# A change to a kernel

A Trainium2 kernel in Tile. Each change is traced through the code before it is run; then its result is given, and at the end why.

## The inputs

From the reference program:

~~~python
D_MODEL = 1024
BATCH = 1
SEQ = 256
DEPTH = 2
GRID_W = 64
CTX_LEN = 256
CHUNK = 128
A_GROUP_DIM = 128
A_GROUPS = D_MODEL // A_GROUP_DIM
D_A = A_GROUPS * A_GROUP_DIM
R_HEADS = 4
R_QK_DIM = D_MODEL // 8
R_V_DIM = D_MODEL // 4
D_RQK = R_HEADS * R_QK_DIM
D_RV = R_HEADS * R_V_DIM
D_IN = 2 * D_A + 2 * D_RQK + 2 * D_RV + 2 * D_MODEL
KV_START = 2 * D_A + D_RQK
KV_END = KV_START + D_RQK + D_RV
ROPE_BASE = 10000.0
MOE_GROUPS = 4
EXPERTS_PER_GROUP = 8
N_EXPERTS = MOE_GROUPS * EXPERTS_PER_GROUP
TOP_K = 2
EXPERT_FF = D_MODEL // 2
MOE_BLOCK = 128
EPS = 1e-6
kernel_name = 'hybrid_sgu_retention_hmoe_dit'
_drawn_inputs = setup_inputs
def setup_inputs(seed: int = 0) -> dict:
    key = jax.random.key(seed)
    ks = jax.random.split(key, 24)
    f32 = jnp.float32
    d = D_MODEL
    def nrm(k, shape, s):
        return jax.random.normal(k, shape, f32) * s
    base_logit = jnp.log(2.0 ** (5.0 + jnp.arange(R_HEADS, dtype=f32)) - 1.0)
    return {
        'x': nrm(ks[0], (BATCH, SEQ, d), 1.0),
        'c': nrm(ks[1], (BATCH, d), 1.0),
        'ctx': nrm(ks[2], (BATCH, CTX_LEN, d), 1.0),
        'c_ctx': nrm(ks[3], (d,), 1.0),
        'w_ada': nrm(ks[4], (DEPTH, d, 6 * d), 0.5 * d ** -0.5),
        'b_ada': nrm(ks[5], (DEPTH, 6 * d), 0.02),
        'g_mix': 1.0 + nrm(ks[6], (DEPTH, d), 0.02),
        'g_ffn': 1.0 + nrm(ks[7], (DEPTH, d), 0.02),
        'w_in': nrm(ks[8], (DEPTH, d, D_IN), d ** -0.5),
        'w_s': nrm(ks[9], (DEPTH, A_GROUPS, CHUNK, CHUNK), CHUNK ** -0.5),
        'b_s': 1.0 + nrm(ks[10], (DEPTH, A_GROUPS, CHUNK), 0.02),
        'g_sgu': 1.0 + nrm(ks[11], (DEPTH, D_A), 0.02),
        'decay_logit': base_logit + nrm(ks[12], (DEPTH, 2, R_HEADS), 0.1),
        'w_pa': nrm(ks[13], (DEPTH, D_A, d), D_A ** -0.5),
        'w_pb': nrm(ks[14], (DEPTH, D_RV, d), D_RV ** -0.5),
        'w_out': nrm(ks[15], (DEPTH, d, d), d ** -0.5),
        'w_group': nrm(ks[16], (DEPTH, d, MOE_GROUPS), d ** -0.5),
        'b_group': nrm(ks[17], (DEPTH, MOE_GROUPS), 0.01),
        'w_erouter': nrm(ks[18], (DEPTH, d, N_EXPERTS), d ** -0.5),
        'b_erouter': nrm(ks[19], (DEPTH, N_EXPERTS), 0.01),
        'w1': nrm(ks[20], (DEPTH, N_EXPERTS, d, EXPERT_FF), d ** -0.5),
        'w3': nrm(ks[21], (DEPTH, N_EXPERTS, d, EXPERT_FF), d ** -0.5),
        'w2': nrm(ks[22], (DEPTH, N_EXPERTS, EXPERT_FF, d), EXPERT_FF ** -0.5),
        'g_final': 1.0 + nrm(ks[23], (d,), 0.02),
    }
def setup_inputs(seed=0):
    import zlib
    import numpy as np
    out = dict(_drawn_inputs(seed))
    spreads = {}
    factors = {'g_mix': 4.774,
     'g_ffn': 3.173,
     'b_s': 5.356,
     'g_sgu': 8.0,
     'b_group': 8.0,
     'b_erouter': 6.847,
     'g_final': 2.905}
    for name, (base, spread) in spreads.items():
        noise = np.random.default_rng([zlib.crc32(name.encode()), seed]).standard_normal(out[name].shape)
        drawn = base * np.exp(spread * noise) if base else spread * noise
        out[name] = jnp.asarray(drawn.astype(out[name].dtype))
    for name, factor in factors.items():
        out[name] = (out[name] * factor).astype(out[name].dtype)
    return out
~~~

## The kernel

This version passes the check below. Parts that the changes do not touch are left out, as marked.

~~~python
import math
from contextlib import ExitStack
import numpy as np
import concourse.bass as bass
import concourse.tile as tile
from concourse import mybir
from concourse.masks import make_identity
from concourse._compat import with_exitstack
F32 = mybir.dt.float32
F32R = mybir.dt.float32r
BF16 = mybir.dt.bfloat16
I32 = mybir.dt.int32
# ... lines 13 to 17 left out
P = 128
D = 1024
KD = D // P
NX = 256
NTOK = 512
# ... lines 23 to 26 left out
EXPERTS = 32
# ... lines 28 to 32 left out
EPS = 1e-6
# ... lines 34 to 49 left out
):
    nc = tc.nc
    depth = w_in.shape[0]
    V, S, G, T = nc.vector, nc.scalar, nc.gpsimd, nc.tensor
    const = ctx.enter_context(tc.tile_pool(name="const", bufs=1))
# ... lines 55 to 59 left out
    ps = ctx.enter_context(tc.tile_pool(name="ps", bufs=8, space=PSUM))
    dr = ctx.enter_context(tc.tile_pool(name="dr", bufs=1, space=DRAM))
    ctx.enter_context(tc.manual_schedule(engines={mybir.EngineType.PE, mybir.EngineType.SP}))
# ... lines 63 to 66 left out
    def bank():
        return ps.tile([P, 512], F32, tag="mm", name=nm("mm"))
    def t2t(shape=(P, 512), dt=F32):
        return t2.tile(list(shape), dt, tag="t2", name=nm("t2"))
    def a4t(shape=(P, D), dt=F32):
        return a4.tile(list(shape), dt, tag="a4", name=nm("a4"))
    def u4t(shape=(P, D), dt=F32):
        return u4.tile(list(shape), dt, tag="u4", name=nm("u4"))
    def small(shape, dt=F32, tag=None, bufs=2):
        return sm.tile(list(shape), dt, tag=tag, name=nm(tag), bufs=bufs)
# ... lines 77 to 80 left out
    crow = t2t((2 * KD, P))
    grow = t2t((4 * KD, P))
    xs = []
    for t in range(4):
        xt = u4t()
        src = x_d[0, t * P:(t + 1) * P] if t < 2 else ctx_d[0, (t - 2) * P:(t - 1) * P]
        nc.sync.dma_start(xt, src)
        xs.append(xt)
        if t == 0:
            nc.sync.dma_start(crow[0:KD], c_d.rearrange("o (k p) -> (o k) p", p=P))
        elif t == 1:
# ... lines 92 to 94 left out
    ident = const.tile([P, P], F32, name="ident")
    make_identity(nc, ident)
    iota = const.tile([P, P], F32, name="iota")
    G.iota(iota, pattern=[[1, P]], base=0, channel_multiplier=0, allow_small_or_imprecise_dtypes=True)
    after_p = t2t((P, P))
    G.iota(after_p, pattern=[[1, P]], base=0, channel_multiplier=-1, allow_small_or_imprecise_dtypes=True)
    upper = const.tile([P, P], BF16, name="upper")
    V.tensor_scalar(out=upper, in0=after_p, scalar1=0.0, scalar2=None, op0=ALU.is_gt)
# ... lines 103 to 109 left out
    ada_d = [dr.tile([2, 6 * D], F32, name=f"ada{l}") for l in range(depth)]
    dec = const.tile([P, 16], F32, name="dec")
    ENG3 = {mybir.EngineType.DVE, mybir.EngineType.Activation, mybir.EngineType.Pool}
    start = ExitStack()
    start.enter_context(tc.manual_schedule(engines=ENG3))
    S.activation(first_silu, mhalf, AF.Silu)
    cst = const.tile([P, KD, 2], F32, name="cst")
    cst32 = u4t((P, KD, 32))
    V.memset(cst32, 0.0)
    gcol = const.tile([P, 4, KD], F32, name="gcol")
    biases = [t2t((P, 256)) for _ in range(2)]
    for b in biases:
        G.memset(b, 0.0)
    def rows_turned():
        S.activation(crow, crow, AF.Silu)
        tp = bank()
        T.transpose(tp[:, 0:2 * KD], crow, ident[0:2 * KD, 0:2 * KD])
        V.tensor_copy(cst32[:, :, 0:2], tp[:, 0:2 * KD].rearrange("p (i k) -> p k i", i=2))
        V.tensor_copy(cst, cst32[:, :, 0:2])
        tp = bank()
        T.transpose(tp[:, 0:4 * KD], grow, ident[0:4 * KD, 0:4 * KD])
# ... lines 131 to 134 left out
    def log_decay():
        lt = t2t((P, 3, 16))
        ax, yy, acc = lt[:, 0], lt[:, 1], lt[:, 2]
        V.tensor_scalar(out=ax, in0=dec, scalar1=-1.0, scalar2=None, op0=ALU.mult)
        V.tensor_tensor(out=ax, in0=ax, in1=dec, op=ALU.min)
        S.activation(yy, ax, AF.Exp)
        V.tensor_scalar(out=ax, in0=yy, scalar1=2.0, scalar2=None, op0=ALU.add)
        V.reciprocal(ax, ax)
        V.tensor_tensor(out=yy, in0=yy, in1=ax, op=ALU.mult)
        V.tensor_tensor(out=ax, in0=yy, in1=yy, op=ALU.mult)
# ... lines 145 to 148 left out
        V.tensor_tensor(out=acc, in0=acc, in1=yy, op=ALU.mult)
        V.tensor_scalar(out=ax, in0=dec, scalar1=0.0, scalar2=None, op0=ALU.min)
        V.scalar_tensor_tensor(out=lgf, in0=acc, scalar=-2.0, in1=ax, op0=ALU.mult, op1=ALU.add)
        V.tensor_scalar(out=lgs[:, 0], in0=lg[:, :, 1], scalar1=-1.0, scalar2=None, op0=ALU.mult)
        V.tensor_scalar(out=lgs[:, 1], in0=lg[:, :, 0], scalar1=float(NX), scalar2=None, op0=ALU.mult)
        V.tensor_scalar(out=lgs[:, 2], in0=lg[:, :, 1], scalar1=float(NX), scalar2=None, op0=ALU.mult)
    def rsqrt(dst, src):
        n = src.shape[-1]
        G.tensor_tensor(out=dst, in0=src, in1=mhalf[:, 0:n], op=ALU.pow)
    def rms_of(ss):
        V.tensor_scalar(out=ss, in0=ss, scalar1=1.0 / D, scalar2=EPS, op0=ALU.mult, op1=ALU.add)
        rs = small([P, 1], tag="rs", bufs=4)
        rsqrt(rs, ss)
        return rs
    def rms_scale(xt):
        junk = t2t((P, D), BF16)
        ss = small([P, 1], tag="ss", bufs=4)
        S.activation(junk, xt, AF.Square, accum_out=ss)
        return rms_of(ss)
    low_by = [V]
    def split_w(raw, shape=(P, 4, 256), view=None):
# ... lines 170 to 172 left out
        S.activation(hi, rv, AF.Copy)
        low_by[0].tensor_tensor(out=lo, in0=rv, in1=hi.bitcast(F32), op=ALU.subtract)
        return hi, lo
    between = ExitStack()
# ... lines 177 to 182 left out
            deferred.pop(0)[1]()
        if background and ticks[0] % (2 if layer[0] else 8):
            background.pop(0)()
    def defer(n, fn):
        deferred.append((ticks[0] + n, fn))
        deferred.sort(key=lambda d: d[0])
# ... lines 189 to 194 stand in the diff
        nc.sync.dma_start(raw, src[kh * 512:(kh + 1) * 512, c0:c0 + 256].rearrange("(k p) n -> p k n", p=P))
        return (lambda: split_w(raw)) if later else split_w(raw)
    def piece_qk(l, h, kh):
        raw = wp.tile([P, 4, 2, P], F32, tag="raw", name=nm("raw"))
        for i, c0 in enumerate((Q0, K0)):
            nc.sync.dma_start(raw[:, :, i], w_in[l, kh * 512:(kh + 1) * 512, c0 + h * DK:c0 + (h + 1) * DK].rearrange("(k p) n -> p k n", p=P))
        hi, lo = split_w(raw, (P, 8, 2, 64), raw.rearrange("p k i (f e) -> p (k i) e f", e=2))
        return (hi.rearrange("p (k i) e f -> p k (i e f)", i=2), lo.rearrange("p (k i) e f -> p k (i e f)", i=2))
    def mm3(out, sh, sl, mh, ml, first, last):
        T.matmul(out, lhsT=sh, rhs=mh, start=first, stop=False)
        T.matmul(out, lhsT=sh, rhs=ml, start=False, stop=False)
        return T.matmul(out, lhsT=sl, rhs=mh, start=False, stop=last)
    coming, ready, taken, layer, units = [], [], [0], [0], []
    def pump(n):
        l = layer[0]
        for _ in range(n):
            j = len(units)
            if j == EXPERTS * 12:
# ... lines 213 to 217 left out
            if 8 <= j < 8 + AHEAD[l] or (tag == "a4" and j < EXPERTS * 12 - 36):
                tl = a4t((P, 2, 512))
            elif tag and tag != "a4" and j < EXPERTS * 12 - 12:
                tl = wp.tile([P, 2, 512], F32, tag=tag, name=nm(tag))
            else:
                tl = u4t((P, 2, 512))
# ... lines 224 to 229 left out
            units.append(tl)
    def fill(n):
        while len(ready) < n and coming:
            ready.append(coming.pop(0)())
    def take():
        fill(3)
        taken[0] += 1
        pump(PRE[layer[0]][0].get(taken[0] - 1, 0))
        return ready.pop(0)
    def feat_major(jobs):
        os_ = [bank() for _ in jobs]
        for kh in range(2):
            wt = take()
            for o, (f, act, t0, t1) in zip(os_, jobs):
                for k in range(4):
                    ah, al = act[kh * 4 + k]
                    i = mm3(o[:, 0:t1 - t0], wt[0][:, k, f * P:(f + 1) * P], wt[1][:, k, f * P:(f + 1) * P],
                            ah[:, t0:t1], al[:, t0:t1], kh == 0 and k == 0, kh == 1 and k == 3)
            tick()
        return os_, i
    def tok_half(jobs, os_, kh, alone=False, between=None):
        wt = take()
        for o, (act, t0) in zip(os_, jobs):
            for k in range(4):
                ah, al = act[kh * 4 + k]
                i = mm3(o, ah[:, t0:t0 + P], al[:, t0:t0 + P], wt[0][:, k], wt[1][:, k], (kh == 0 or alone) and k == 0, (kh == 1 or alone) and k == 3)
            if between:
                between()
        return i
    def tok_major(jobs):
        os_ = [bank()[:, 0:256] for _ in jobs]
# ... lines 261 to 264 left out
    def split_act(dst_hi, dst_lo, src, eng=None):
        S.activation(dst_hi, src, AF.Copy)
        (eng or G).tensor_tensor(out=dst_lo, in0=src, in1=dst_hi.bitcast(F32), op=ALU.subtract)
    def ada_bias(l, v):
        b = t2t((P, 256))
        G.memset(b, 0.0)
        nc.sync.dma_start(b[0:P:32, :], b_ada[l, v * D:(v + 1) * D].rearrange("(j n) -> j n", j=4))
        return b
    raws, nexts = [], []
    def ada_raw(l, v, k, alloc=u4t):
        raw = alloc((P, 4, 256))
        nc.sync.dma_start(raw, w_ada[l, k * P:(k + 1) * P, v * D:(v + 1) * D].rearrange("p (j n) -> p j n", j=4))
        return raw
    HALF = D // 2
    def ada_first_bias(c):
        b = biases[c]
        for i in range(2):
            for v in range(2):
                nc.sync.dma_start(b[64 * v + i:64 * v + 64:32, :],
                                  b_ada[0, v * D + c * HALF:v * D + (c + 1) * HALF].rearrange("(j n) -> j n", j=2))
    def ada_first(c):
        o = bank()
        units_ = []
        def load():
            k = len(units_)
            raw = u4t((P, 2, HALF))
            nc.sync.dma_start(raw, w_ada[0, k * P:(k + 1) * P, 0:2 * D].rearrange("p (v n) -> p v n", v=2)[:, :, c * HALF:(c + 1) * HALF])
            units_.append(raw)
        def step(k):
            for v in range(2):
                for j in range(2):
                    g = 32 * (2 * v + j)
                    T.matmul(o[g:g + 32, 0:256], lhsT=cst32[:, k, :], rhs=units_[k][:, v, j * 256:(j + 1) * 256], start=(k == 0),
                             stop=(k == KD - 1), tile_position=(0, g))
        def finish(b):
            r = t2t((P, 256))
            V.tensor_tensor(out=r, in0=o[:, 0:256], in1=b, op=ALU.add)
            o2 = bank()
            for c_ in range(2):
                T.transpose(o2[:, c_ * P:(c_ + 1) * P], r[:, c_ * P:(c_ + 1) * P], ident)
# ... lines 305 to 391 left out
        for hh in range(2):
# ... lines 393 to 421 left out
    def plan(l):
        va_order = [(pc, kh) for pc in range(4) for kh in range(2)]
        if l == 0:
            va_order.sort(key=lambda a: (a[0] >= HEAD, a[1] if a[0] < HEAD else a[0], a[0] if a[0] < HEAD else a[1]))
        for kh, src, cols in ([(kh, w_in, VA0 + pc * 256) for pc, kh in va_order]
                              + [(kh, w_in, U0 + pc * 256) for pc in range(4) for kh in range(2)]
                              + [(kh, w, c0 + pc * 256) for pc in range(4) for w, c0 in ((w_in, GA0), (w_pa, 0)) for kh in range(2)]):
            coming.append(lambda kh=kh, src=src, cols=cols: piece(src[l], cols, kh))
        for h in range(HEADS):
            coming.extend([lambda kh=kh, h=h: piece_qk(l, h, kh) for kh in range(2)])
            coming.extend([lambda kh=kh, c=c: piece(w_in[l], c, kh) for c in (V0 + h * DV, GR0 + h * DV) for kh in range(2)])
        coming.extend([lambda kh=kh, c=c: piece(w_in[l], GB0 + c * 256, kh) for c in range(4) for kh in range(2)])
        coming.extend([lambda kh=kh, c=c: piece(w_pb[l], c * 256, kh) for c in range(4) for kh in range(2)])
        coming.extend([lambda kh=kh, c=c: out_piece(l, c, kh) for c in range(4) for kh in range(2)])
    plan(0)
    for l in range(depth):
        last = l == depth - 1
        layer[0], taken[0] = l, 0
        units.clear()
        nt = 2 if last else 4
# ... lines 442 to 444 left out
        def normed(ts):
            r = []
            for t in ts:
                rs = rms_scale(xs[t])
                xx = xs[t]
# ... lines 450 to 487 left out
                        (G if w[2] == "G" else V).tensor_tensor(out=lo_, in0=h, in1=hi.bitcast(F32), op=ALU.subtract)
        if not last:
            xx = normed(range(2))
# ... lines 491 to 591 left out
        for pc in range(4):
# ... lines 593 to 599 left out
            else:
                os_, _ = tok_major(tj)
# ... lines 602 to 609 left out
        V.tensor_scalar(out=vr[:, 0:nt], in0=mv[:, 0:nt, 1], scalar1=EPS, scalar2=None, op0=ALU.add)
# ... lines 611 to 623 left out
        for pc in range(4):
            os_, _ = feat_major(fj)
# ... lines 626 to 645 left out
        for pc in range(4):
# ... lines 647 to 650 left out
            os_, _ = feat_major(fj)
# ... lines 652 to 656 left out
            os_, _ = feat_major([(f, yT, 0, nq) for f in range(2)])
# ... lines 658 to 665 left out
        for h in range(HEADS):
# ... lines 667 to 675 left out
            os_, _ = feat_major(qkj)
# ... lines 677 to 709 left out
            def values(scs=scs, yb=yb, vh=vh, vl=vl, gr=gr):
                st = small([P, 4, 6], tag="ost")
                mv = small([P, 4, 2], tag="omv")
                rs = small([P, 4], tag="ors")
# ... lines 714 to 737 left out
            os_, _ = tok_major(kvj)
# ... lines 739 to 741 left out
            os_, _ = tok_major(tj)
# ... lines 743 to 758 left out
        for _ in range(ns):
# ... lines 760 to 762 left out
        routing = ExitStack()
        routing.enter_context(tc.manual_schedule(engines=ENG3))
# ... lines 765 to 775 left out
        res = []
        for t in range(nt):
            if l == 0:
                rt = u4t()
# ... lines 780 to 782 left out
            res.append(rt)
        split = nt == 4
        h2 = [u4t() for _ in range(nt)]
# ... lines 786 to 788 left out
        oh = small([P, 4, 2, EXPERTS], tag="oh", bufs=1)
        ohs = small([P, 4, EXPERTS], BF16, tag="ohs", bufs=1)
# ... lines 791 to 793 left out
        def residual(pc, ts, os_, ms):
            cs = slice(pc * 256, (pc + 1) * 256)
            for t, o in zip(ts, os_):
                V.tensor_tensor(out=o, in0=o, in1=ms[t // 2][:, 0], op=ALU.mult)
            for t, o in zip(ts, os_):
                V.tensor_tensor(out=res[t][:, cs], in0=res[t][:, cs], in1=o, op=ALU.add)
            for t, o in zip(ts, os_):
                (G if pc < 3 else V).tensor_tensor(out=h2[t][:, cs], in0=res[t][:, cs], in1=ms[t // 2][:, 1], op=ALU.mult)
            for t, o in zip(ts, os_):
                S.activation(o, res[t][:, cs], AF.Square, accum_out=ssq[:, t, pc:pc + 1])
        def turned(pc, ts):
            o = bank()
            for j, t in enumerate(ts):
                for f in range(2):
                    T.transpose(o[:, (2 * j + f) * P:(2 * j + f + 1) * P], h2[t][:, pc * 256 + f * P:pc * 256 + (f + 1) * P], ident)
            r = t2t()
            n = 2 * len(ts) * P
            S.activation(r[:, 0:n], o[:, 0:n], AF.Copy)
            return r
        def logits(pc, ts, r, o):
            for j, t in enumerate(ts):
                for f in range(2):
                    T.matmul(o[:, t * 36:(t + 1) * 36], lhsT=r[:, (2 * j + f) * P:(2 * j + f + 1) * P], rhs=wr[:, 2 * pc + f],
                             start=(f == 0), stop=(f == 1))
        def route_piece(pc):
            rs_ = [turned(pc, (2 * i, 2 * i + 1)) for i in range(ns)]
            def rest():
                o = bank()
# ... lines 822 to 829 left out
        for pc in range(3):
            os_, _ = tok_major([(mT[t // 2], t % 2 * P) for t in range(nt)])
# ... lines 832 to 834 left out
        wts = [take() for _ in range(2)]
        sh2 = []
        for i in range(ns):
            tl = u4t()
            nc.sync.dma_start(tl, ada_d[l][i, 3 * D:4 * D].partition_broadcast(P))
            sh2.append(tl)
        pump(PRE[l][1])
        def out_tile(t, amid=None):
            o = bank()
# ... lines 844 to 851 left out
        def final(t):
            V.tensor_reduce(out=rs4[:, t:t + 1], in_=ssq[:, t], axis=X, op=ALU.add)
            V.tensor_scalar(out=rs4[:, t:t + 1], in0=rs4[:, t:t + 1], scalar1=1.0 / D, scalar2=EPS, op0=ALU.mult, op1=ALU.add)
            rsqrt(rs4[:, t:t + 1], rs4[:, t:t + 1])
        def scaled(t):
            S.activation(h2[t], h2[t], AF.Copy, scale=rs4[:, t:t + 1])
            G.tensor_tensor(out=h2[t], in0=h2[t], in1=sh2[t // 2], op=ALU.add)
        def first_part(t):
            h2h[t] = u4t((P, D), F32R)
            S.activation(h2h[t], h2[t], AF.Copy)
        def second_part(t, eng):
            h2l[t] = u4t((P, D), F32R)
            eng.tensor_tensor(out=h2l[t], in0=h2[t], in1=h2h[t].bitcast(F32), op=ALU.subtract)
# ... lines 865 to 867 left out
        lob = bank()
# ... lines 869 to 875 left out
        for op in ("o0 r o1 R t0 o2 l0 t1 s0 O3 l2 t3 s1 l3" if nt == 4 else "o0 r t0 o1 R l0 t1 l1").split():
# ... lines 877 to 879 left out
            elif op == "R":
                rest()
            elif op[0] == "o":
                gate_c = out_tile(t)
            elif op[0] == "O":
                gate_c = out_tile(t, {2: lambda: last_logits(1), 5: lambda: last_turned(2)})
            elif op[0] == "t":
                last_turned(t)
            elif op[0] == "s":
# ... lines 889 to 894 stand in the diff
        if split:
            for t in range(nt):
                first_part(t)
            second_part(0, G)
        lrv, lobv = lr[:, 0:nt], lob[:, 0:nt * 36].rearrange("p (t e) -> p t e", e=36)
        V.tensor_tensor(out=lobv, in0=lobv, in1=lrv, op=ALU.add)
        V.tensor_tensor(out=lobv, in0=lobv, in1=rs4[:, 0:nt, None].to_broadcast([P, nt, 36]), op=ALU.mult)
        V.tensor_tensor(out=lo[:, 0:nt, 0:36].rearrange("p (s t) e -> p s t e", t=2), in0=lobv.rearrange("p (s t) e -> p s t e", t=2),
                        in1=rc[:, 0:ns, None, :].to_broadcast([P, ns, 2, 36]), op=ALU.add)
# ... lines 904 to 914 left out
        V.tensor_tensor(out=goh, in0=iota[:, None, 0:GROUPS].to_broadcast([P, nt, GROUPS]),
                        in1=gf.to_broadcast([P, nt, GROUPS]), op=ALU.is_equal)
        V.tensor_scalar(out=goh, in0=goh, scalar1=-LOW, scalar2=LOW, op0=ALU.mult, op1=ALU.add)
        ein = lr[:, :, 0:EXPERTS]
        V.tensor_tensor(out=ein[:, 0:nt].rearrange("p t (g e) -> p t g e", g=GROUPS),
                        in0=lo[:, 0:nt, 0:32].rearrange("p t (g e) -> p t g e", g=GROUPS),
                        in1=goh[:, :, :, None].to_broadcast([P, nt, GROUPS, PER_GROUP]), op=ALU.add)
# ... lines 922 to 928 left out
        ohp = lob[:, 320:320 + nt * EXPERTS].rearrange("p (t e) -> p t e", e=EXPERTS)
        for j, dst in ((1, ohp), (0, oh[:, 0:nt, 0])):
            V.tensor_tensor(out=dst, in0=iota[:, None, 0:EXPERTS].to_broadcast([P, nt, EXPERTS]),
                            in1=efp[:, :, j:j + 1].to_broadcast([P, nt, EXPERTS]), op=ALU.is_equal)
        V.tensor_tensor(out=ohs[:, 0:nt], in0=ohp, in1=oh[:, 0:nt, 0], op=ALU.add)
        pp = bank()
        for t in range(nt):
            for s in range(t + 1):
                T.matmul(pp[:, t * EXPERTS:(t + 1) * EXPERTS], lhsT=ones_bf if s < t else upper, rhs=ohs[:, s],
                         start=(s == 0), stop=(s == t))
# ... lines 939 to 944 stand in the diff
        where = lr[:, :, 0:EXPERTS]
        def slots(e0, n, pm, src, ts):
            V.tensor_tensor(out=pm[:, ts, 0:n * CAP].rearrange("p t (e s) -> p t e s", e=n),
                            in0=iota[:, None, None, 1:CAP + 1].to_broadcast([P, ts.stop - ts.start, n, CAP]),
                            in1=src[:, ts, e0:e0 + n, None].to_broadcast([P, ts.stop - ts.start, n, CAP]), op=ALU.is_equal)
        if split:
            pm = a4t((P, 4, 256), F32R)
            slots(0, 4, pm, far, slice(0, 2))
            slots(0, 4, pm, far, slice(2, 4))
            for t in range(1, nt):
                second_part(t, V)
        else:
            pm = t2t((P, 4, P), F32R)
            slots(0, 2, pm, far, slice(0, nt))
        V.tensor_copy(where[:, 0:nt], far)
        negm = small([P, 4, 1], tag="negm", bufs=1)
        V.tensor_scalar(out=negm[:, 0:nt], in0=gm[:, 0:nt, 0:1], scalar1=-1.0, scalar2=None, op0=ALU.mult)
# ... lines 962 to 964 left out
        V.tensor_tensor(out=dex[:, 0:nt], in0=em[:, 0:nt, 1:2], in1=em[:, 0:nt, 0:1], op=ALU.subtract)
        for t in range(nt):
            S.activation(ge, lo[:, t, 32:32 + GROUPS], AF.Exp, bias=negm[:, t], accum_out=gs[:, t])
# ... lines 968 to 972 left out
        def place(base, n, dst):
            for t in range(nt):
                V.tensor_scalar(out=dst[:, t, 0:n], in0=iota[:, 0:n], scalar1=base[:, 2 * t:2 * t + 1], scalar2=None, op0=ALU.is_equal)
                V.scalar_tensor_tensor(out=dst[:, t, 0:n], in0=iota[:, 0:n], scalar=base[:, 2 * t + 1:2 * t + 2], in1=dst[:, t, 0:n].bitcast(F32),
                                       op0=ALU.is_equal, op1=ALU.add)
        def dispatch_some(pm, n, xg, hh, o=None, ks=range(4)):
            o = o or bank()
            for k in ks:
                for t in range(nt):
                    T.matmul(o[:, k * n:(k + 1) * n], lhsT=h2[t].rearrange("t (a p j) -> t a j p", p=P, j=2)[:, hh * 2 + k // 2, k % 2], rhs=pm[:, t, 0:n].bitcast(F32),
                             start=(t == 0), stop=(t == nt - 1))
            if ks[-1] == 3:
                S.activation(xg[:, hh * 4:hh * 4 + 4, 0:n], o[:, 0:4 * n].rearrange("p (k n) -> p k n", k=4), AF.Copy)
            return o
        def gather(pm, n, hh, o=None, ts=range(nt)):
            o = o or bank()
            for t in ts:
                for part in range(2):
                    T.matmul(o[0:n, :], lhsT=pm[:, t, 0:n], rhs=(h2l if part else h2h)[t][:, hh * 512:(hh + 1) * 512],
                             start=(t == 0 and part == 0), stop=(t == nt - 1 and part == 1))
            return o
        def gathered(o, n):
            y = t2t()
            V.tensor_copy(y[0:n], o[0:n])
            return y
        def spread(y, n, xg, hh):
            o = bank()
            for k in range(4):
                T.transpose(o[:, k * n:(k + 1) * n], y[0:n].rearrange("n (a p j) -> n a j p", p=P, j=2)[:, k // 2, k % 2], ident[0:n, 0:n])
            S.activation(xg[:, hh * 4:hh * 4 + 4, 0:n], o[:, 0:4 * n].rearrange("p (k n) -> p k n", k=4), AF.Copy)
        def dispatch(pm, n, xg, hh):
            if split:
# ... lines 1005 to 1007 left out
        def places(base, n):
            pm = t2t((P, 4, P), F32R)
            place(base, n, pm)
            return pm
        def quad_places(q):
            pm = a4t((P, 4, 256), F32R)
            slots(4 * q, 4, pm, where, slice(0, nt))
            return pm
        def quad_tiles():
            return [a4t((P, 4, 256)) for _ in range(2)]
        def quad_block(pm, xq, k, held):
            if k % 2 == 0:
                held.append(bank())
            o = held[-1]
            for t in range(nt):
                for part in range(2):
                    T.matmul(o[:, k % 2 * 256:(k % 2 + 1) * 256],
                             lhsT=(h2l if part else h2h)[t].rearrange("t (a p j) -> t a j p", p=P, j=2)[:, k // 2, k % 2], rhs=pm[:, t],
                             start=(t == 0 and part == 0), stop=(t == nt - 1 and part == 1))
            if k % 2:
                S.activation(xq[k // 4][:, k % 4 - 1:k % 4 + 1], o.rearrange("p (k n) -> p k n", k=2), AF.Copy)
        def pair_places(pr):
            pm = t2t((P, 4, P), F32R)
            slots(2 * pr, 2, pm, where, slice(0, nt))
            return pm
        def combine_parts(pm, n, w, pt=None):
            o = bank()
            for t in range(nt):
                T.transpose(o[0:n, t * P:(t + 1) * P], pm[:, t, 0:n].bitcast(F32), ident)
            pt = t2t((P, NTOK), F32R) if pt is None else pt
            S.activation(pt[0:n, 0:nq], o[0:n, 0:nq], AF.Copy)
            m = n // CAP
            o = bank()
            for t in range(nt):
                T.matmul(o[0:n, 0:2 * m], lhsT=pm[:, t, 0:n], rhs=w(t), start=(t == 0), stop=(t == nt - 1))
            sw = small([P, 2], tag="sw", bufs=3)
            for e2 in range(m):
                for n2 in range(2):
                    V.tensor_reduce(out=sw[n2 * 64:(n2 + 1) * 64, e2:e2 + 1], in_=o[e2 * 64:(e2 + 1) * 64, 2 * e2:2 * e2 + 2], axis=X, op=ALU.add)
            return pt, sw
        def expert(xg, s0, wa, wb, wc, mid=None, after_in=None, after_turn=None, banks=1):
            o = bank()
            for k in range(KD):
# ... lines 1051 to 1053 left out
                for h, w in ((0, wb), (1, wa)):
                    T.matmul(o[h * 64:(h + 1) * 64, :], lhsT=x[:, s0:s0 + 64], rhs=w(k), start=(k == 0), stop=(k == KD - 1),
                             tile_position=(0, 64 * h))
            hh = t2t()
# ... lines 1058 to 1061 left out
            o = bank()
            for s in range(4):
                T.transpose(o[:, s * 64:(s + 1) * 64], hh[0:64, s * P:(s + 1) * P], ident[0:64, 0:64])
            hTt = t2t((P, 4, 64))
            S.activation(hTt, o[:, 0:256].rearrange("p (s n) -> p s n", s=4), AF.Copy)
            if after_turn:
                after_turn()
            o = [bank() for _ in range(banks)]
            for s in range(4):
                for n in range(2):
                    T.matmul(o[n % banks][n * 64:(n + 1) * 64, :], lhsT=hTt[:, s], rhs=wc(s)[:, n * 512:(n + 1) * 512],
                             start=(s == 0), stop=(s == 3), tile_position=(0, 64 * n))
            return [o[n % banks][n * 64:(n + 1) * 64, :] for n in range(2)]
        def weighted(o, e2, sw, ys):
            for n in range(2):
                src, w = o[n], sw[n * 64:(n + 1) * 64, e2:e2 + 1]
                dh, dl = (ys[n][e2 * 64:(e2 + 1) * 64, part] for part in range(2))
                S.activation(dh, src, AF.Copy, scale=w)
                V.scalar_tensor_tensor(out=dl, in0=src, scalar=w, in1=dh.bitcast(F32), op0=ALU.mult, op1=ALU.subtract)
        g2 = []
        def collected(pt, ys, n, t, hh):
            o = bank()
            for part in range(2):
                T.matmul(o, lhsT=pt[0:n, t * P:(t + 1) * P], rhs=ys[hh][0:n, part], start=(part == 0), stop=(part == 1))
            return o
        def gated(o, t, hh, eng):
            hs = slice(hh * 512, (hh + 1) * 512)
# ... lines 1089 to 1098 stand in the diff
            for part in range(2):
                for k in range(4):
                    for t in range(nt):
                        T.matmul(held0[k // 2][:, k % 2 * 256:(k % 2 + 1) * 256],
                                 lhsT=(h2l if part else h2h)[t].rearrange("t (a p j) -> t a j p", p=P, j=2)[:, k // 2, k % 2], rhs=pm[:, t],
                                 start=(k % 2 == 0 and t == 0 and part == 0), stop=(k % 2 == 1 and t == nt - 1 and part == 1))
            for k in range(0, 4, 2):
                S.activation(xg[0][0][:, k:k + 2], held0[k // 2].rearrange("p (k n) -> p k n", k=2), AF.Copy)
# ... lines 1107 to 1109 left out
        wm = lo[:, :, 0:EXPERTS]
        wml = small([P, 4, EXPERTS, 2], F32R, tag="wml", bufs=1)
# ... lines 1112 to 1114 left out
        def weights():
# ... lines 1116 to 1121 left out
            wt_ = t2t((P, 4, EXPERTS))
            for j in range(2):
                V.tensor_tensor(out=(wt_ if j else wm)[:, 0:nt], in0=oh[:, 0:nt, j],
                                in1=wgt[:, 0:nt, j:j + 1].to_broadcast([P, nt, EXPERTS]), op=ALU.mult)
            V.tensor_tensor(out=wm[:, 0:nt], in0=wm[:, 0:nt], in1=wt_[:, 0:nt], op=ALU.add)
            S.activation(wml[:, 0:nt, :, 0], wm[:, 0:nt], AF.Copy)
            V.tensor_tensor(out=wml[:, 0:nt, :, 1], in0=wm[:, 0:nt], in1=wml[:, 0:nt, :, 0].bitcast(F32), op=ALU.subtract)
            V.tensor_copy(cn, pc_[:, 0:EXPERTS])
        cn = small([P, EXPERTS], tag="cn", bufs=1)
        def blocks():
            ov, oe, zero, os2 = (a for a in [t2t((P, 4, EXPERTS))] for a in (a[:, 0], a[:, 1], a[:, 2], a[:, 3]))
# ... lines 1133 to 1139 left out
            sel = t2t((P, 4, 2, EXPERTS))
# ... lines 1141 to 1148 left out
            V.tensor_tensor(out=selv, in0=ohv, in1=os2[:, None, :].to_broadcast([P, W, EXPERTS]), op=ALU.mult)
# ... lines 1150 to 1157 left out
            V.scalar_tensor_tensor(out=blk[:, 0:W], in0=ost[:, 0:W], scalar=float(EXPERTS - 1), in1=mq[:, 0:W], op0=ALU.add, op1=ALU.add)
# ... lines 1159 to 1162 left out
            le = t2t((P, 16, EXPERTS))
            V.tensor_tensor(out=le, in0=iota[:, 0:16, None].to_broadcast([P, 16, EXPERTS]), in1=oe[:, None, :].to_broadcast([P, 16, EXPERTS]), op=ALU.is_ge)
            V.tensor_reduce(out=bend, in_=le, axis=X, op=ALU.add)
            V.tensor_copy(novi, oe[:, EXPERTS - 1:EXPERTS])
        def weights_of(pr):
            return lambda t: wml[:, t, 2 * pr:2 * pr + 2].rearrange("p e s -> p (e s)")
        todo, parts, pms = None, [None] * 17, [pm] + [None] * 16
        def slots_of(pr):
            return pms[pr // 2][:, :, pr % 2 * P:(pr % 2 + 1) * P] if split else pms[pr]
        def parts_of(pr):
            parts[pr] = combine_parts(slots_of(pr), P, weights_of(pr), a4t((P, NTOK), F32R) if pr == EXPERTS // 2 - 1 else None)
        held = []
# ... lines 1175 to 1177 left out
        for e in range(EXPERTS):
            pr, e2 = divmod(e, 2)
            q, e4 = divmod(e, 4)
            more = pr + 1 < EXPERTS // 2
            more4 = split and q + 1 < EXPERTS // 4
            half = []
            def rest_of_pair():
                dispatch(pms[0], P, xg[0], 1)
                weights()
            def rest_of_quad():
                for k in (6, 7):
                    quad_block(pms[0], xg[0], k, held0)
# ... lines 1190 to 1197 stand in the diff
                    if more4 and e4 == 1:
                        blocks_of(q + 1, (0, 1))
                    elif more4 and e4 == 3:
                        parts_of(pr + 1)
                        blocks_of(q + 1, (4,))
                elif more:
                    if xg[1] is None:
                        xg[1] = a4t((P, KD, P))
# ... lines 1206 to 1212 stand in the diff
                        row_everywhere(g2[0])
                if split:
                    if e4 == 0:
# ... lines 1216 to 1230 stand in the diff
                    if last:
                        nc.sync.dma_start(tl[0:1], ada_d[l][i:i + 1, 5 * D:6 * D])
                    else:
                        nc.sync.dma_start(tl, ada_d[l][i, 5 * D:6 * D].partition_broadcast(P))
                    g2.append(tl)
            pump(12 * (e + 3) - len(units))
            fs = expert_weights(e)
            units[12 * e:12 * e + 12] = [None] * 12
            if e2 == 0 and more and not split:
                pms[pr + 1] = pair_places(pr + 1)
# ... lines 1241 to 1246 stand in the diff
                ys = [a4t((P, 2, 512), F32R) for _ in range(2)]
            weighted(o, e2, parts[pr][1], ys)
# ... lines 1249 to 1257 stand in the diff
        with tc.If(nov > 0):
            with tc.For_i(0, nov, 1):
                oneh = small([P, 16], tag="oneh", bufs=1)
                V.tensor_scalar(out=oneh, in0=iota[:, 0:16], scalar1=cntr, scalar2=None, op0=ALU.is_equal)
                pick = small([P, 16], tag="pick", bufs=1)
                cur = small([P, 2], tag="cur", bufs=1)
# ... lines 1264 to 1268 left out
                V.tensor_scalar(out=sb, in0=cntr, scalar1=float(CAP), scalar2=float(EXPERTS * CAP), op0=ALU.mult, op1=ALU.add)
# ... lines 1270 to 1275 left out
                wo = t2t((P, 5, EXPERTS))
                we = wo[:, 4:5]
                V.tensor_scalar(out=we[:, 0], in0=iota[:, 0:EXPERTS], scalar1=cur[:, 0:1], scalar2=None, op0=ALU.is_equal)
                V.tensor_tensor(out=wo[:, 0:nt], in0=wm[:, 0:nt], in1=we.to_broadcast([P, nt, EXPERTS]), op=ALU.mult)
# ... lines 1280 to 1282 left out
                S.activation(wcl[:, 0:nt, 0], wc_[:, 0:nt], AF.Copy)
                V.tensor_tensor(out=wcl[:, 0:nt, 1], in0=wc_[:, 0:nt], in1=wcl[:, 0:nt, 0].bitcast(F32), op=ALU.subtract)
                po, so = combine_parts(pm, CAP, lambda t: wcl[:, t])
                ev = nc.values_load(cure[0:1, 0:1], engines=(mybir.EngineType.SP,), min_val=0, max_val=EXPERTS - 1)
                fs = []
                for wd, m in ((w1, KD), (w3, KD), (w2, 4)):
# ... lines 1289 to 1292 left out
                    for i in range(4):
                        tl = u4t((P, q, 1024 // q))
                        nc.sync.dma_start(tl, src[:, i])
                        tls.append(tl)
                    fs.append(lambda k, tls=tls, q=q: tls[k // q][:, k % q])
                o = expert(xo, 0, fs[0], fs[1], fs[2])
                yo = [u4t((P, 2, 512), F32R) for _ in range(2)]
# ... lines 1300 to 1347 stand in the diff
        'w_pa', 'w_pb', 'w_out', 'w_group', 'b_group', 'w_erouter', 'b_erouter', 'w1', 'w3', 'w2', 'g_final']
def _rotary_table():
    n_freq = DK // 4
    inv = (np.float32(10000.0) ** (-np.arange(n_freq, dtype=np.float32) / np.float32(n_freq))).astype(np.float32)
    rows = NX // GRID_W
    row = np.repeat(np.arange(rows, dtype=np.float32), GRID_W)
    col = np.tile(np.arange(GRID_W, dtype=np.float32), rows)
    ang = np.concatenate([row[:, None] * inv, col[:, None] * inv], axis=-1).T
    co, si = np.cos(ang), np.sin(ang)
    return np.stack([np.concatenate([co, co]), np.concatenate([si, -si])], axis=1).astype(np.float32)
def kernel(**inputs):
# ... lines 1359 to 1362 left out
    for name in _INS + ['rotary']:
        a = _rotary_table() if name == 'rotary' else np.ascontiguousarray(inputs[name])
        arrays[f"in_{name}_dram"] = a
        args.append(nc.dram_tensor(f"in_{name}_dram", a.shape, mybir.dt.from_np(a.dtype), kind="ExternalInput").ap())
    args.append(nc.dram_tensor("out_0_dram", (1, NX, D), F32, kind="ExternalOutput").ap())
# ... lines 1368 to 1371 left out
~~~

## The check

Each version is built for the chip and then run in the instruction-level simulator with its race detector on. The run must end, and the outputs must be finite and agree with the reference within bounds. A version can fail by a data race, a semaphore race, a deadlock, NaN or inf, wrong values, a read of memory that it has not written, or a refusal by the build. The simulator fills memory that was never written with NaN and refuses most reads of bytes that still belong to an earlier tile. Tile gives a tile its slot at its first write; tiles of one tag take their slots in the order in which the code first writes them, while other ready work may be reordered; a deadlock over slots is found when the kernel is built.

## Change 1, to the kernel above

~~~diff
--- before.py
+++ after.py
@@ -189,6 +189,10 @@
     def flush():
         while deferred:
             deferred.pop(0)[1]()
+    def keep_busy(n):
+        o = bank()
+        for _ in range(n):
+            T.matmul(o[:, 0:P], lhsT=ident, rhs=iota, start=True, stop=True)
     later = []
     def piece(src, c0, kh):
         raw = wp.tile([P, 4, 256], F32, tag="raw", name=nm("raw"))
@@ -889,6 +893,8 @@
                 scaled_at_once(t)
             else:
                 last_logits(t)
+        if last:
+            keep_busy(15)
         for t in range(nt - 2, nt):
             scaled(t)
         pump(PRE[l][2])
@@ -939,6 +945,8 @@
         pc_ = bank()
         for t in range(nt):
             T.matmul(pc_[:, 0:EXPERTS], lhsT=ones_bf, rhs=ohs[:, t], start=(t == 0), stop=(t == nt - 1))
+        if last:
+            keep_busy(3)
         far = lob[:, 0:nt * EXPERTS].rearrange("p (t e) -> p t e", e=EXPERTS)
         V.scalar_tensor_tensor(out=far, in0=pp[:, 0:nt * EXPERTS].rearrange("p (t e) -> p t e", e=EXPERTS), scalar=1.0, in1=ohs[:, 0:nt],
                                op0=ALU.add, op1=ALU.mult)
@@ -1089,10 +1097,9 @@
             y = t2t()
             V.tensor_tensor(out=y, in0=o, in1=g2[t // 2][:, hs], op=ALU.mult)
             eng.tensor_tensor(out=res[t][:, hs], in0=res[t][:, hs], in1=y, op=ALU.add)
-        def collect(pt, ys, n, eng):
-            for t in range(nt):
-                for hh in range(2):
-                    gated(collected(pt, ys, n, t, hh), t, hh, eng)
+        def collect(pt, ys, n, eng, which=slice(None)):
+            for t, hh in [(t, hh) for t in range(nt) for hh in range(2)][which]:
+                gated(collected(pt, ys, n, t, hh), t, hh, eng)
         if split:
             xg = [quad_tiles(), None]
             held0 = [bank() for _ in range(2)]
@@ -1190,8 +1197,12 @@
                 weights()
             mids = {2: lambda: [quad_block(pms[0], xg[0], k, held0) for k in (4, 5)], 3: rest_of_quad} if split else {4: rest_of_pair}
             def after_in(e=e, pr=pr, e2=e2, q=q, e4=e4, half=half, todo=todo, more=more, more4=more4):
-                if e2 == 0 and todo:
+                if split and q == EXPERTS // 4 - 1:
+                    collect(*todo, P, G, (slice(0, 3), slice(3, 6), slice(0, 3), slice(4, 7))[e4])
+                elif e2 == 0 and todo:
                     collect(*todo, P, G)
+                if last and e == EXPERTS - 1:
+                    keep_busy(5)
                 if e == 0:
                     parts_of(0)
                 if split:
@@ -1206,7 +1217,7 @@
                     if e2:
                         parts_of(pr + 1)
                     half.append(dispatch_some(pms[pr + 1], P, xg[(pr + 1) % 2], e2, None, range(2)))
-            def after_turn(e=e, pr=pr, e2=e2, q=q, e4=e4, half=half, more=more, more4=more4):
+            def after_turn(e=e, pr=pr, e2=e2, q=q, e4=e4, half=half, todo=todo, more=more, more4=more4):
                 if e == 1:
                     blocks()
                     if last:
@@ -1216,15 +1227,12 @@
                         parts_of(pr + 1)
                     elif more4:
                         blocks_of(q + 1, ((2,), (3,), (5, 6, 7))[e4 - 1])
+                    else:
+                        collect(*todo, P, G, (slice(6, 8), slice(3, 4), slice(7, 8))[e4 - 1])
                 elif more:
                     dispatch_some(pms[pr + 1], P, xg[(pr + 1) % 2], e2, half[0], range(2, 4))
-                if not last and e == EXPERTS - 1:
-                    routing.close()
-                    between.enter_context(tc.manual_schedule(engines=ENG3))
-                    plan(l + 1)
-                    later.append(1)
-                    fill(3)
-                    later.clear()
+                if last and e == EXPERTS - 1:
+                    keep_busy(2)
             if e == 1:
                 for i in range(ns):
                     tl = u4t()
@@ -1241,6 +1249,15 @@
             if e4 == 1 and more4:
                 pms[q + 1] = quad_places(q + 1)
                 xg[(q + 1) % 2] = quad_tiles()
+            if not last and e == EXPERTS - 1:
+                routing.close()
+                between.enter_context(tc.manual_schedule(engines=ENG3))
+                plan(l + 1)
+                later.append(1)
+                fill(3)
+                later.clear()
+                for i in range(3):
+                    ready[i] = ready[i]()
             o = expert(xg[(q if split else pr) % 2], (e4 if split else e2) * 64, *fs, mids if e == 0 else None, after_in, after_turn,
                        2 if e == EXPERTS - 1 else 1)
             if e2 == 0:
@@ -1249,9 +1266,16 @@
             if e2:
                 todo = (parts[pr][0], ys)
         if last:
-            routing.close()
             gfin = u4t()
             nc.sync.dma_start(gfin, g_final.partition_broadcast(P))
+        keep_busy(6)
+        os_ = {(t, hh): collected(*todo, P, t, hh) for hh in range(2) for t in range(2)}
+        y10 = t2t()
+        S.activation(y10, os_[1, 0], AF.Copy)
+        G.tensor_tensor(out=y10, in0=y10, in1=g2[0][:, 0:512], op=ALU.mult)
+        G.tensor_tensor(out=res[1][:, 0:512], in0=res[1][:, 0:512], in1=y10, op=ALU.add)
+        for t, hh in ((0, 0), (0, 1), (1, 1)):
+            gated(os_[t, hh], t, hh, V)
         nov = nc.values_load(novi[0:1, 0:1], min_val=0, max_val=16)
         cntr = small([P, 1], tag="cntr", bufs=1)
         V.memset(cntr, 0.0)
@@ -1300,48 +1324,37 @@
                 weighted(o, 0, so, yo)
                 collect(po, yo, CAP, V)
                 V.tensor_scalar(out=cntr, in0=cntr, scalar1=1.0, scalar2=None, op0=ALU.add)
-        with tc.manual_schedule(engines=ENG3) if last else ExitStack():
-            sq = small([P, 2, 2], tag="sq", bufs=1)
-            junk = t2t((P, 512), BF16)
+        if not last:
+            os_.update(((t, hh), collected(*todo, P, t, hh)) for t in range(2, nt) for hh in range(2))
+            keep_busy(5)
+        sq = small([P, 2, 2], tag="sq", bufs=1)
+        junk = t2t((P, 512), BF16)
+        def square(t, hh):
+            S.activation(junk, res[t][:, hh * 512:(hh + 1) * 512], AF.Square, scale=D ** -0.5, accum_out=sq[:, t, hh:hh + 1])
+        def scale_of(t):
+            ss = small([P, 1], tag="ss", bufs=4)
+            V.tensor_scalar(out=ss, in0=sq[:, t, 0:1], scalar1=sq[:, t, 1:2], scalar2=EPS, op0=ALU.add, op1=ALU.add)
+            rs = small([P, 1], tag="rs", bufs=4)
+            rsqrt(rs, ss)
+            return rs
+        for t in range(2):
+            for hh in range(2):
+                square(t, hh)
+        scales = [scale_of(0), None]
+        if not last:
+            xx = [u4t() for _ in range(2)]
+        for t in range(2):
+            if t:
+                scales[1] = scale_of(1)
             if not last:
-                ready[0] = ready[0]()
-                low_by[0] = G
-                ready[1] = ready[1]()
-                low_by[0] = V
-            os_ = {(t, hh): collected(*todo, P, t, hh) for t0 in range(0, nt, 2) for hh in range(2) for t in (t0, t0 + 1)}
-            y10 = t2t()
-            def square(t, hh):
-                S.activation(junk, res[t][:, hh * 512:(hh + 1) * 512], AF.Square, scale=D ** -0.5, accum_out=sq[:, t, hh:hh + 1])
-            def scale_of(t):
-                ss = small([P, 1], tag="ss", bufs=4)
-                V.tensor_scalar(out=ss, in0=sq[:, t, 0:1], scalar1=sq[:, t, 1:2], scalar2=EPS, op0=ALU.add, op1=ALU.add)
-                rs = small([P, 1], tag="rs", bufs=4)
-                rsqrt(rs, ss)
-                return rs
-            S.activation(y10, os_[1, 0], AF.Copy)
-            G.tensor_tensor(out=y10, in0=y10, in1=g2[0][:, 0:512], op=ALU.mult)
-            G.tensor_tensor(out=res[1][:, 0:512], in0=res[1][:, 0:512], in1=y10, op=ALU.add)
-            for t, hh in ((0, 0), (0, 1), (1, 1)):
-                gated(os_[t, hh], t, hh, V)
-                square(t, hh)
-            square(1, 0)
-            scales = [scale_of(0), None]
-            if not last:
-                xx = [u4t() for _ in range(2)]
-            for t in range(2):
-                if t:
-                    scales[1] = scale_of(1)
-                if not last:
-                    V.tensor_scalar(out=xx[t], in0=res[t], scalar1=scales[t], scalar2=None, op0=ALU.mult)
-                else:
-                    for hh in range(2):
-                        hs = slice(hh * 512, (hh + 1) * 512)
-                        V.scalar_tensor_tensor(out=res[t][:, hs], in0=res[t][:, hs], scalar=scales[t], in1=gfin[:, hs], op0=ALU.mult, op1=ALU.mult)
-                        nc.sync.dma_start(out_d[0, t * P:(t + 1) * P, hs], res[t][:, hs])
-            if not last:
-                low_by[0] = G
-                ready[2] = ready[2]()
-                low_by[0] = V
+                V.tensor_scalar(out=xx[t], in0=res[t], scalar1=scales[t], scalar2=None, op0=ALU.mult)
+            else:
+                for hh in range(2):
+                    hs = slice(hh * 512, (hh + 1) * 512)
+                    V.scalar_tensor_tensor(out=res[t][:, hs], in0=res[t][:, hs], scalar=scales[t], in1=gfin[:, hs], op0=ALU.mult, op1=ALU.mult)
+                    nc.sync.dma_start(out_d[0, t * P:(t + 1) * P, hs], res[t][:, hs])
+        if last:
+            routing.close()
         rest_of = [] if last else [lambda t=t, hh=hh, o=os_[t, hh], f=gated: f(o, t, hh, G) for t in (2, 3) for hh in range(2)]
         xs = res
 _INS = ['x', 'c', 'ctx', 'c_ctx', 'w_ada', 'b_ada', 'g_mix', 'g_ffn', 'w_in', 'w_s', 'b_s', 'g_sgu', 'decay_logit',
~~~

### Trace

1. Hunks in order.
- H1: new `keep_busy(n)`: one `bank()` (tag mm, 8 slots), n fp32 matmuls `ident` x `iota` into `o[:, 0:P]`, no reader.
- H2, H3: `keep_busy(15)` before `scaled`, `keep_busy(3)` after `pc_`, last layer only.
- H4: `collect` gains a slice `which` over the (t, hh) list.
- H5: `after_in` collects slices of `todo` in quad 7 when `split`; `keep_busy(5)` at e=31, last layer.
- H6, H7: `after_turn` binds `todo` and collects further slices; the plan/fill block leaves, `keep_busy(2)` enters.
- H8: plan/fill block placed before `expert` at e=31; three `split_w` calls run at once on `wp` tiles.
- H9: `keep_busy(6)`, four `collected` banks and the gating of `res[0]`, `res[1]` move above `tc.If`; `y10` in t2.
- H10: tail loses its own schedule block; four more banks for t=2,3 plus `keep_busy(5)`; `routing.close()` moves to the end for the last layer.

2. `keep_busy` operands. `ident` and `iota` are [128,128] F32 in SBUF, written at the start by `make_identity` and `G.iota`. The output is 128 fp32 columns, 512 B inside one 2 KiB bank. Each matmul has `start=True` and goes into the one bank of its own `keep_busy` call. The Trainium skill, PSUM page, states that the first-matmul flag clears bits only in the bank holding the output, so no other group is disturbed. The values are the finite 0..127.

3. Do the slices cover each (t, hh) once? `split` means nt=4, a list of 8 entries. `todo` is set after odd e.
- e=28 (e4=0): `todo` is pair 13. `after_in` takes 0:3. `after_turn` has e4==0 and runs `parts_of(15)` only.
- e=29 (e4=1): `todo` is still pair 13. `after_in` takes 3:6; `after_turn` index 0 takes 6:8. Pair 13 is complete, 8 of 8. Then `todo` becomes pair 14.
- e=30 (e4=2): 0:3, then index 1 gives 3:4.
- e=31 (e4=3): 4:7, then index 2 gives 7:8. Pair 14 is complete.
- Pair 15: t=0,1 above the `If`, t=2,3 below it through `rest_of`.
For q<7 and the last layer the `elif e2 == 0 and todo` path is the old one. The `else` in `after_turn` sits under `if split`, with `more4` false and e4>0, so only e=29..31 reach it. No term is lost or doubled.

4. Longer lives of `ys` and `pt`. Pair 13's `ys` (two a4 tiles) now live until `after_turn` of e=29. Pair 14's `ys` were first written by `weighted` after e=28. Pair 14's live until `after_turn` of e=31, beside pair 15's, written after e=30. So four `ys` tiles overlap where two did before. Other a4 users in quad 7: `pms[7]` (read by `parts_of(15)` at e=28, then free), `xg` of quad 7 (2 tiles, to e=31), and `parts[15]` `pt` (1). No new quad tiles come after e=25. `pump` stops using a4 for j >= 348, which is expert 29 onward. The peak at e=31 is 4+2+1 = 7. In earlier quads the passing code holds two `pms`, four `xg` and two `ys`, 8 tiles plus weights. The new peak lies below that count. The a4 `bufs` line is left out.

5. `pt` of pair 14 is a t2 tile made by `parts_of(14)` in `after_in` of e=27, formerly last read at e=30 `after_in`, now at e=31 `after_turn`. Beside it are at most pair 13's `pt` (up to e=29), `hh`, `hTt` and the transient `y` tiles. Each `y` is written by V and released by G's add, which waits on nothing later. The `hh` and `hTt` lifetimes are as before. `pt` of pair 13 overlaps with 14 up to e=29, and they overlapped at e=27, 28 already. The t2 `bufs` line is left out; the printed growth is duration, not count.

6. PSUM in the expert loop. `after_in` at e=29: the h bank is live, three `collected` banks follow, each released by V's `gated` multiply. At e=31 of layer 0: two output banks after `after_turn`. Peak under 8 unless `held` banks linger, and quad 7 issues no `blocks_of`. PE order is the traced order under the manual schedule; a `collected` matmul waits on `ys` written by S and V earlier in trace order, so no backward wait arises.

7. PSUM in routing, last layer. At `keep_busy(15)`: `lob` and at most the few banks of `out_tile`/`turned`. At `keep_busy(3)`: `lob`, `pp`, `pc_`, plus 1 = 4. `pp` is read by V right after. An unread bank is released once its own matmuls end.

8. PSUM at the tail. Before the `If`: two expert output banks (released by `weighted`), 1 busy bank, 4 `collected` = 7. The busy bank is only written, the others are written and read before `tc.If`, so none crosses the block, fewer than before. After it, layer 0: 4 banks held until `rest_of` runs in the next layer, plus 1 busy = 5. The old tail held the same four t=2,3 banks into the next layer.

9. H8, the riskiest move. `fill(3)` with `later` set issues three `raw` DMAs; all three lambdas then run `split_w`, S copy and V subtract into hi/lo tiles whose tags are left out (lines 170 to 172). Do those tags have free slots while expert 31 has not run? `pump` places weights in `wp` tags only for j < 372, experts up to 30. Expert 31 uses u4 alone. At this trace point expert 30's matmuls are all earlier on PE, so every `wp` weight slot is released without any later instruction. The `raw` DMAs stand on SP after `pump` for e=31, where `len(units)` is already at 384. Three hi and three lo tiles is what `take` holds through `fill(3)` everywhere else. They are now live across the `If`, as are `res`, `h2h` and `h2l`. S and V run these splits before expert 31's activations under `between`; they wait on the DMA, V also on S's copy, and where a slot held expert 30's weights on its matmuls, all of it earlier work, which delays but closes no cycle.

10. Order of additions into `res`. Pair 15 for t=0,1 is now added before the overflow loop's `collect(po, yo, CAP, V)`; sums commute up to rounding. `square` for t=0,1 is traced after the `If`, so it reads the complete rows, and `sq[:, t, 0:2]` is written for both halves before `scale_of(t)`. `todo` tiles `pt` (a4) and `ys` still cross the `If` in layer 0, as before; in the last layer they no longer do. `y10` is released before the loop.

11. Engines and removed waits. G touches `y10`, `g2`, `res`, all SBUF; PSUM banks are read by S and V only. `os_[1, 0]` is read by S alone, the other three by V alone, so no bank has two readers. The removed code held schedule contexts and `low_by` switches, no explicit semaphores. In the last layer `routing` now stays open over the `If`; layer 0 already had `between`, the same engine set, open there. `scale_of` keeps V then G then V in trace order: `ss0`, `rs0`, outputs of tile 0, `ss1`.

12. Weighing. The slices cover pairs 13, 14 and 15 exactly once, the bank counts made above are at 7 or below, and every new read has an earlier writer. The residual risk is a slot deadlock from unseen `bufs` of a4, t2 or the `wp` hi/lo tags. The riskiest new access is the early `split_w` at e=31, closed by `j < EXPERTS * 12 - 12` keeping expert 31 out of `wp`. The version is expected to pass.

Verdict before the run: it passes the check (chance of passing: 77 in 100).

### Result

The version passed the check. It also gave the right result on a Trainium2 chip.

## Why change 1 passed

A near version deadlocked:

~~~text
DeadlockException: Deadlock detected!
Tile mm_1793_9251 (needed by I-9216, BassTileConditionalBlock from kernel.py::1282) is waiting for a slot of tag 'mm' of pool 'ps' (bufs=8); only 4 of that tag's slots are held (by mm_1776_9175, mm_1777_9178, mm_1778_9181, mm_1779_9184), but this control-flow block can't start until as many are free as its body uses.
If the tiles on a line above must be live at the same time, raise bufs= for their tag or give some of them another tag.
  line 1381, in kernel: with tile.TileContext(nc) as tc:
~~~

From that version to this one:

~~~diff
--- before.py
+++ after.py
@@ -1270,5 +1270,5 @@
             nc.sync.dma_start(gfin, g_final.partition_broadcast(P))
         keep_busy(6)
-        os_ = {(t, hh): collected(*todo, P, t, hh) for t0 in range(0, nt, 2) for hh in range(2) for t in (t0, t0 + 1)}
+        os_ = {(t, hh): collected(*todo, P, t, hh) for hh in range(2) for t in range(2)}
         y10 = t2t()
         S.activation(y10, os_[1, 0], AF.Copy)
@@ -1325,35 +1325,35 @@
                 collect(po, yo, CAP, V)
                 V.tensor_scalar(out=cntr, in0=cntr, scalar1=1.0, scalar2=None, op0=ALU.add)
-        if True:
+        if not last:
+            os_.update(((t, hh), collected(*todo, P, t, hh)) for t in range(2, nt) for hh in range(2))
+            keep_busy(5)
+        sq = small([P, 2, 2], tag="sq", bufs=1)
+        junk = t2t((P, 512), BF16)
+        def square(t, hh):
+            S.activation(junk, res[t][:, hh * 512:(hh + 1) * 512], AF.Square, scale=D ** -0.5, accum_out=sq[:, t, hh:hh + 1])
+        def scale_of(t):
+            ss = small([P, 1], tag="ss", bufs=4)
+            V.tensor_scalar(out=ss, in0=sq[:, t, 0:1], scalar1=sq[:, t, 1:2], scalar2=EPS, op0=ALU.add, op1=ALU.add)
+            rs = small([P, 1], tag="rs", bufs=4)
+            rsqrt(rs, ss)
+            return rs
+        for t in range(2):
+            for hh in range(2):
+                square(t, hh)
+        scales = [scale_of(0), None]
+        if not last:
+            xx = [u4t() for _ in range(2)]
+        for t in range(2):
+            if t:
+                scales[1] = scale_of(1)
             if not last:
-                keep_busy(9)
-            sq = small([P, 2, 2], tag="sq", bufs=1)
-            junk = t2t((P, 512), BF16)
-            def square(t, hh):
-                S.activation(junk, res[t][:, hh * 512:(hh + 1) * 512], AF.Square, scale=D ** -0.5, accum_out=sq[:, t, hh:hh + 1])
-            def scale_of(t):
-                ss = small([P, 1], tag="ss", bufs=4)
-                V.tensor_scalar(out=ss, in0=sq[:, t, 0:1], scalar1=sq[:, t, 1:2], scalar2=EPS, op0=ALU.add, op1=ALU.add)
-                rs = small([P, 1], tag="rs", bufs=4)
-                rsqrt(rs, ss)
-                return rs
-            for t in range(2):
+                V.tensor_scalar(out=xx[t], in0=res[t], scalar1=scales[t], scalar2=None, op0=ALU.mult)
+            else:
                 for hh in range(2):
-                    square(t, hh)
-            scales = [scale_of(0), None]
-            if not last:
-                xx = [u4t() for _ in range(2)]
-            for t in range(2):
-                if t:
-                    scales[1] = scale_of(1)
-                if not last:
-                    V.tensor_scalar(out=xx[t], in0=res[t], scalar1=scales[t], scalar2=None, op0=ALU.mult)
-                else:
-                    for hh in range(2):
-                        hs = slice(hh * 512, (hh + 1) * 512)
-                        V.scalar_tensor_tensor(out=res[t][:, hs], in0=res[t][:, hs], scalar=scales[t], in1=gfin[:, hs], op0=ALU.mult, op1=ALU.mult)
-                        nc.sync.dma_start(out_d[0, t * P:(t + 1) * P, hs], res[t][:, hs])
-            if last:
-                routing.close()
+                    hs = slice(hh * 512, (hh + 1) * 512)
+                    V.scalar_tensor_tensor(out=res[t][:, hs], in0=res[t][:, hs], scalar=scales[t], in1=gfin[:, hs], op0=ALU.mult, op1=ALU.mult)
+                    nc.sync.dma_start(out_d[0, t * P:(t + 1) * P, hs], res[t][:, hs])
+        if last:
+            routing.close()
         rest_of = [] if last else [lambda t=t, hh=hh, o=os_[t, hh], f=gated: f(o, t, hh, G) for t in (2, 3) for hh in range(2)]
         xs = res
~~~

The weak spot is the `mm` tag (`bufs=8`) at `tc.If(nov > 0)`. The change moves the last pair's `collected` calls for t=0,1 above that block. The line that keeps it right is `os_ = {(t, hh): collected(*todo, P, t, hh) for hh in range(2) for t in range(2)}`. It makes 4 banks, for t=0,1. `S.activation(y10, os_[1, 0], AF.Copy)` reads one and `gated` reads three, all above the block, so none is held into it. The banks for t=2,3 are made by `os_.update(...)` below the block.

The near version kept `for t0 in range(0, nt, 2)`. With nt=4 that makes 8 banks above the block. Four of them are read only by `rest_of`, which runs after the block. The message counts 4 held slots, `mm_1776_9175` to `mm_1779_9184`, likely those t=2,3 banks.

The deciding rule, as the message puts it: a control-flow block can't start until as many slots of a tag are free as its body uses, which here, with `bufs=8`, can be at most 8. The printed lines of the body call `bank()` at least 13 times (2 in `combine_parts`, 3 in `expert`, 8 in `collect`), and the lines that fill `xo` are left out; 4 slots were free. The held banks wait on code after the block, so the build found a deadlock. The kernel before the change had the same 8-bank line, but below the block.

The trace in hindsight. Step 8 decided it: the four `collected` banks are "written and read before `tc.If`, so none crosses the block". It did not state the block's slot rule, and step 12 ranked the early `split_w` as riskiest; the near run shows the tail banks were the live risk.

At least two claims are false. The first, step 8: "fewer than before". No `collected` or expert output bank crossed the block before either, since the old `os_` stood below it: 0 and 0. The second, step 4: earlier quads do not hold "two `pms`". `pms[q]` is last read by `parts_of(pr + 1)` at e4 == 0, and `pms[q + 1]` is first written at e4 == 1; the second tile of the next quad's `xg` is first written in `after_turn` at e4 == 3, after the last read of the current `xg`, so the count is one `pms`, three `xg` and two `ys`, 6 tiles plus weights. The new peak of 7 lies above that count, not below it.

Steps 4, 5 and 9 rested on left-out `bufs` lines and the hi/lo tags; step 6 on left-out `blocks_of`. The successful build settles those slot doubts for a4, t2, `wp` and `mm`.

To carry over. When bank-producing calls move above a `tc.If` or `tc.For_i`, list each tile of that tag whose last reader lies after the block, and compare the slots left free with what the block's body uses of the tag.
